# A change to a kernel

A Trainium2 kernel in Tile. Each change is traced through the code before it is run; then its result is given, and at the end why.

## The inputs

From the reference program:

~~~python
D_MODEL = 2048
BATCH = 1
SEQ = 512
DEPTH = 1
N_META = 16
CONV_K = 4
GDN_HEADS = 8
GDN_DK = 128
GDN_DV = 128
GDN_CHUNK = 64
GLA_HEADS = 4
GLA_DK = 128
GLA_DV = 256
GLA_CHUNK = 16
GLA_GATE_RANK = 16
GLA_GATE_NORMALIZER = 16.0
GDN_QK = GDN_HEADS * GDN_DK
GDN_V = GDN_HEADS * GDN_DV
GLA_QK = GLA_HEADS * GLA_DK
GLA_V = GLA_HEADS * GLA_DV
MIX_WIDTH = GDN_V + GLA_V
D_FF = -(-8 * D_MODEL // (3 * 256)) * 256
IN_SPLITS = (2 * GDN_QK + GDN_V, GDN_V, GDN_HEADS, GDN_HEADS, GLA_QK, GLA_QK, GLA_V, GLA_V, GLA_GATE_RANK)
D_IN = sum(IN_SPLITS)
IN_OFFSETS = tuple(int(i) for i in np.cumsum(IN_SPLITS)[:-1])
NORM_EPS = 1e-6
kernel_name = "hybrid_gdn_gla_meta_block"
_first_inputs = setup_inputs
_narrow_inputs = setup_inputs
~~~

The reference program's inputs, by name, type and shape:

~~~text
x: float32 [1, 512, 2048]
meta_tokens: float32 [16, 2048]
attn_norm_w: float32 [1, 2048]
w_in: float32 [1, 2048, 7200]
gdn_conv_w: float32 [1, 4, 3072]
gdn_a_log: float32 [1, 8]
gdn_dt_bias: float32 [1, 8]
gdn_norm_w: float32 [1, 128]
gla_gate_w2: float32 [1, 16, 512]
gla_gate_b: float32 [1, 512]
gla_norm_w: float32 [1, 256]
w_out: float32 [1, 2048, 2048]
ffn_norm_w: float32 [1, 2048]
w_gate: float32 [1, 2048, 5632]
w_up: float32 [1, 2048, 5632]
w_down: float32 [1, 5632, 2048]
final_norm_w: float32 [2048]
~~~

## The kernel

This version passes the check below. Parts that the changes do not touch are left out, as marked.

~~~python
import math
from contextlib import ExitStack
import concourse.bass as bass
import concourse.tile as tile
from concourse import mybir
from concourse.masks import make_identity
from concourse._compat import with_exitstack
F32 = mybir.dt.float32
F32R = mybir.dt.float32r
I32 = mybir.dt.int32
AF = mybir.ActivationFunctionType
ALU = mybir.AluOpType
AX = mybir.AxisListType.X
PSUM = bass.MemoryType.PSUM
DRAM = bass.MemoryType.DRAM
P = 128
D = 2048
KT = D // P
NM = 16
T = 512
NT = T // P
L = NM + T
HL = L // 2
DFF = 5632
# ... lines 25 to 32 left out
RAW = 2
WB = 3
DMA_NS = (500, 3500)
SEM_NS = 200
WARM = 9
ORDER = "q0 k0 a0 v0 q1 k1 v1 q2 k2 v2 q3 k3 v3 Q0 V0 V1 Q1 V2 V3 z0 z1 z2 z3 R0 R1 R2 R3"
ZC = 1
EAGER = 1
LATE = 3
SPARE = 2
LIM = 6500
SP_CONV = 2
SP_GLA = 2
SQ = 1
SG = 1
# ... lines 48 to 54 stand in the diff
class Clock:
    now = 0.0
    last = None
    dma = 0.0
    chain = 0.0
class Paced:
    def __init__(self, eng, clock, fixed, rate):
        self.eng, self.clock, self.fixed, self.rate = eng, clock, fixed, rate
        self.end = 0.0
    def __getattr__(self, name):
        f, ck = getattr(self.eng, name), self.clock
        def issue(*args, **kw):
            out = kw.get("out", args[0] if args else None)
            if name == "dma_start":
                ck.dma = max(ck.dma + DMA_NS[0], ck.chain + DMA_NS[1])
            elif self.rate is None:
                n = math.prod(out.shape[1:])
                cost = n / 2.4 * (1 if kw.get("rhs", out).dtype == F32R else 4) + 4
                ck.now += cost
                ck.chain = max(ck.chain, ck.now) + SEM_NS
            elif hasattr(out, "shape"):
                hop = SEM_NS - 60 if ck.last is not self else 0
                ck.last = self
                self.end = max(self.end, ck.now, ck.chain + hop) + self.fixed + math.prod(out.shape[1:]) / self.rate
                ck.chain = self.end + 60
# ... lines 80 to 86 left out
):
    nc = tc.nc
    clock = Clock()
    V, A, G, PE, SP = (Paced(*a) for a in (
        (nc.vector, clock, 80, 0.96), (nc.scalar, clock, 170, 1.4), (nc.gpsimd, clock, 200, 0.8),
        (nc.tensor, clock, 0, None), (nc.sync, clock, 0, 1.0)))
    mm = PE.matmul
    LN_EXP = "natural_log_exp_and_others"
    def pool(stack, name, **kw):
        return stack.enter_context(tc.tile_pool(name=name, bufs=kw.pop("bufs", 1), **kw))
# ... lines 97 to 99 left out
    psM = pool(ctx, "psM", bufs=4, space=PSUM)
# ... lines 101 to 108 left out
    def pm(name):
        return psM.tile([P, 512], F32, name=name, tag="m")
    live, promised = [0], [0]
    def ta(name, w=L):
        live[0] += 1
        return ar.tile([P, 536], F32, name=name, tag="a")[:, 0:w]
    def tb(name, dt=F32):
        return mx.tile([P, 2, P], dt, name=name, tag="b", bufs=TB)
    def two(ap):
        return ap.rearrange("p (h c) -> p h c", h=2)
# ... lines 119 to 127 stand in the diff
        clock.chain = clock.now
    def step(t):
        clock.chain = clock.now
        clock.dma = 0.0
        t[1] = math.inf
        try:
            t[1] = (next(t[0]) or 0) + max(clock.chain, clock.dma)
        except StopIteration:
            tasks.remove(t)
    def spawn(gen):
        tasks.append([gen, 0])
    def drain():
        while tasks:
            clock.now += 500
            tick()
    def need(ok):
        stop = clock.now + 1e6
        while not ok():
            assert clock.now < stop
            clock.now += 200
            tick()
    hooks = []
    flags = set()
    def until(f):
        while f not in flags:
            yield
    def free(n):
        live[0] -= n
    def room(n, spare):
        while live[0] + n > AR - spare:
            yield
    def room_now(n):
        promised[0] -= n
        need(lambda: live[0] + n <= AR)
    held = {}
    def acquire(tag, n=1):
        while held.get(tag, 0) >= n:
            yield
        held[tag] = held.get(tag, 0) + 1
    def release(tag):
        held[tag] -= 1
    granules = []
    state = {"dma": 0, "split": 0}
    def grow(i):
        while len(granules) <= i and jobs:
            next_job()
    def fetch(i, eng=A):
        grow(i)
        while state["dma"] <= min(i, len(granules) - 1):
            g = granules[state["dma"]]
            pl, tag, n = g.get("place", (None, "raw", RAW))
            g["raw"] = (pl or wp).tile([P, g["kk"], g["cols"]], F32, name="raw", tag=tag, bufs=n)
            for ap, c in g["loads"]:
                eng.dma_start(out=g["raw"][:, :, c:c + ap.shape[-1]], in_=ap)
            state["dma"] += 1
    def split(i):
        grow(i)
        while state["split"] <= min(i, len(granules) - 1):
            fetch(state["split"])
            g = granules[state["split"]]
            state["split"] += 1
            raw = g.pop("raw")
            if "split" in g:
                g["w"] = g["split"](raw)
# ... lines 192 to 195 left out
            A.copy(out=h, in_=raw)
            V.tensor_tensor(out=l, in0=raw, in1=h.bitcast(F32), op=ALU.subtract)
            g["w"] = (h, l)
    def run_granules(a, b):
        for i in range(a, b):
            g = granules[i]
            split(i + WB - 2)
            fetch(i + WB + RAW - 2)
            for n, u in enumerate(g["units"]):
                u(*g["w"])
                clock.chain = clock.now
                if n == (5 if hooks else 0):
                    split(i + WB - 1)
                if hooks:
                    hooks.pop(0)()
                else:
                    tick()
            split(i + WB - 1)
            g.pop("w", None)
            if g["after"]:
                g["after"]()
    A.preload_act_table_set(LN_EXP)
    ident = const.tile([P, P], F32, name="ident")
    make_identity(nc, ident)
    onesR = const.tile([P, P], F32R, name="onesR")
    ones = onesR.bitcast(F32)
    one_c = const.tile([P, 1], F32, name="one_c")
    V.memset(one_c, 1.0)
    V.tensor_copy(out=onesR, in_=one_c.to_broadcast([P, P]))
# ... lines 225 to 232 left out
    mt = [mx.tile([P, 4, 2, P], F32, name="nt", tag="nt", bufs=2).rearrange("p a b c -> p (a b c)") for _ in range(2)]
    A.dma_start(out=rowsA[96:112], in_=attn_w.rearrange("o (r c) -> (o r) c", c=P))
    A.dma_start(out=rowsA[112:128], in_=ffn_w.rearrange("o (r c) -> (o r) c", c=P))
    A.dma_start(out=rowsA[0:96], in_=conv_w.rearrange("o i (t c) -> (o i t) c", c=P))
    for g in range(2):
        A.dma_start(out=mt[g][0:NM], in_=meta[:, 1024 * g:1024 * g + 1024])
# ... lines 239 to 254 left out
    def t_consts():
        G.affine_select(out=tri, in_=ones, pattern=[[1, P]], compare_op=ALU.is_ge, fill=0.0, base=0,
                        channel_multiplier=-1)
        G.tensor_tensor(out=suR, in0=ones, in1=tri, op=ALU.subtract)
# ... lines 259 to 266 left out
        def blocks(dst, step, w):
            n, m = dst.shape[1:]
            G.affine_select(out=dst, in_=ones[:, 0:n * m].rearrange("p (n m) -> p n m", m=m),
                            pattern=[[-step, n], [0, m]], compare_op=ALU.is_ge, fill=0.0, base=0, channel_multiplier=1)
            G.affine_select(out=dst, in_=dst, pattern=[[step, n], [0, m]], compare_op=ALU.is_ge, fill=0.0,
# ... lines 272 to 278 left out
        SP.dma_start(out=rowsB[0:1], in_=gdn_w)
        SP.dma_start(out=rowsB[1:3], in_=gla_w.rearrange("o (r c) -> (o r) c", c=P))
        SP.dma_start(out=rowsB[3:7], in_=gate_b.rearrange("o (r c) -> (o r) c", c=P))
        SP.dma_start(out=alog_b, in_=a_log[0].partition_broadcast(P))
        SP.dma_start(out=dtb_b, in_=dt_bias[0].partition_broadcast(P))
        SP.dma_start(out=idd[0:32, :], in_=ident[0:32, 0:32])
        SP.dma_start(out=idd[32:33, :], in_=ident[64:65, 0:32])
        yield
        cps = pm("cps")
        PE.transpose(out=cps[:, 0:P], in_=rowsB, identity=ident)
        V.tensor_copy(out=colB, in_=cps[:, 0:8])
        flags.add("consts")
    def rstd_of(dst, ssq, n):
        A.activation(out=dst, in_=ssq, func=AF.Ln, bias=eps_c[0:ssq.shape[0]], scale=1.0 / n)
        A.activation(out=dst, in_=dst, func=AF.Exp, scale=-0.5)
    def row_bcast(*jobs):
        for _, cols, dg in jobs:
            n, t = cols.shape
            V.tensor_tensor(out=dg[0:n, 0:t * n].rearrange("p (t n) -> p t n", n=n),
                            in0=ident[0:n, None, 0:n].to_broadcast([n, t, n]),
                            in1=cols.unsqueeze(2).to_broadcast([n, t, n]), op=ALU.mult)
        yield
        for dst, cols, dg in jobs:
            n, t = cols.shape
            ps = pm("rb")
            mm(out=ps[:, 0:t * n], lhsT=ones[0:n, :], rhs=dg[0:n, 0:t * n], start=True, stop=True)
            V.tensor_copy(out=dst, in_=ps[:, 0:t * n])
# ... lines 306 to 311 left out
    ssq = const.tile([P, NT, 4], F32, name="ssq")
    ssm4 = const.tile([NM, 4], F32, name="ssm4")
    ssm = const.tile([NM, 1], F32, name="ssm")
    rs4 = const.tile([P, NT], F32, name="rs4")
    xq = [[ta(f"x{g}_{t}", 512) for t in range(NT)] for g in range(4)]
    def load_x(g):
        for t in range(NT):
            SP.dma_start(out=xq[g][t], in_=xv[:, t, 512 * g:512 * g + 512])
    def n_meta():
        mps = pm("mps")
        for k in range(KT):
            PE.transpose(out=mps[:, NM * k:NM * k + NM], in_=mt[k // 8][0:NM, P * (k % 8):P * (k % 8) + P],
                         identity=ident[0:NM, 0:NM])
        mtmp = flat(tb("mtmp")).rearrange("p (k c) -> p k c", c=NM)
        V.tensor_tensor(out=mtmp, in0=mps[:, 0:256].rearrange("p (k c) -> p k c", c=NM),
                        in1=aw.unsqueeze(2).to_broadcast([P, KT, NM]), op=ALU.mult)
        for i, n in enumerate((nA, nB)):
            A.copy(out=n[0][:, :, 0:NM], in_=mtmp[:, 8 * i:8 * i + 8, :])
            V.tensor_tensor(out=n[1][:, :, 0:NM], in0=mtmp[:, 8 * i:8 * i + 8, :],
                            in1=n[0][:, :, 0:NM].bitcast(F32), op=ALU.subtract)
    n_done = [0]
    def n_tile(k):
        ps = pm("xT")
        for t in range(NT):
            PE.transpose(out=ps[:, P * t:P * t + P], in_=xq[k // 4][t][:, P * (k % 4):P * (k % 4) + P],
                         identity=ident)
        h, l = nk(k)
        A.activation(out=h[:, NM:L], in_=ps, func=AF.Copy, scale=aw[:, k:k + 1])
        V.scalar_tensor_tensor(out=l[:, NM:L], in0=ps, scalar=aw[:, k:k + 1], in1=h[:, NM:L].bitcast(F32),
                               op0=ALU.mult, op1=ALU.subtract)
# ... lines 342 to 345 left out
        A.activation(out=junk(), in_=xq[g][t], func=AF.Square, accum_out=ssq[:, t, g:g + 1])
    def m_sq(g):
        A.activation(out=junk()[0:NM], in_=mt[g // 2][0:NM, 512 * (g % 2):512 * (g % 2) + 512], func=AF.Square,
                     accum_out=ssm4[:, g:g + 1])
    def t_norm():
        V.tensor_reduce(out=rs4, in_=ssq, axis=AX, op=ALU.add)
        V.tensor_reduce(out=ssm, in_=ssm4, axis=AX, op=ALU.add)
        rstd_of(rs4, rs4, D)
        rstd_of(ssm, ssm, D)
        yield
        yield from row_bcast((R1[:, 0:NM], ssm, mx.tile([P, L], F32, name="dg", tag="sg1", bufs=SG)),
                             (R1[:, NM:L], rs4, mx.tile([P, L], F32, name="dg", tag="sq", bufs=SQ)))
        flags.add("R1")
    w_in_v = w_in[0].rearrange("(k p) c -> p k c", p=P)
    def job(loads, evac, full=True, cols=256, mw=P, kk=4, after=None, mid=None, begin=None, hv=None):
# ... lines 361 to 363 left out
        def unit(ct, k, i):
            def f(wh, wl):
                if k == 0:
                    if ct == 0 and begin:
                        begin()
                    bank[ct] = [pd("dn") for _ in hv]
                w_h, w_l = (w[:, i, mw * ct:mw * ct + mw] for w in (wh, wl))
                need(lambda: k < n_done[0])
                n_h, n_l = nk(k)
                for lhs, mov, pi in ((w_h, n_h, 0), (w_h, n_l, 1), (w_l, n_h, 2)):
                    for hi, (a, b) in enumerate(hv):
                        mm(out=bank[ct][hi][0:mw, 0:b - a], lhsT=lhs, rhs=mov[:, a:b],
                           start=(k == 0 and pi == 0), stop=(k == KT - 1 and pi == 2))
                if k == KT - 1:
                    need(lambda: "R1" in flags)
# ... lines 379 to 381 left out
        for g in range(KT // kk):
            granules.append(dict(
                loads=[(w_in_v[:, kk * g:kk * g + kk, c0:c0 + w], c) for c0, w, c in loads], kk=kk, cols=cols,
                units=[unit(ct, kk * g + i, i) for ct in range(nct) for i in range(kk)],
                after=after if g == KT // kk - 1 else mid if g == KT // kk // 2 - 1 else None))
    def r1_evac(dst):
        def ev(ct, ps, a, b):
            V.tensor_tensor(out=dst[ct][:, a:b], in0=ps, in1=R1[0:ps.shape[0], a:b], op=ALU.mult)
# ... lines 390 to 401 left out
    def ab_job():
        hv = [(0, HL), (HL, L)]
        bank = []
        def split_ab(raw):
            w = wp.tile([P, 8, 64], F32R, name="wab", tag="wh", bufs=WB)
            A.copy(out=w[:, :, 0:32], in_=raw)
            V.tensor_tensor(out=w[:, :, 32:64], in0=raw, in1=w[:, :, 0:32].bitcast(F32), op=ALU.subtract)
            return (w,)
        def unit(k):
            def f(w):
                if k == 0:
                    bank.extend(pd("dn") for _ in hv)
                n_h, n_l = nk(k)
                for rows, mov, first in ((32, n_l, False), (64, n_h, False)) if k else ((64, n_h, True), (32, n_l, False)):
                    for ps, (a, b) in zip(bank, hv):
                        mm(out=ps[0:rows, 0:HL], lhsT=w[:, k % 8, 0:rows], rhs=mov[:, a:b], start=first,
                           stop=(k == KT - 1 and rows == 64))
                if k == KT - 1:
                    for ps, (a, b) in zip(bank, hv):
                        V.tensor_tensor(out=abT[:, a:b], in0=ps[0:64, 0:HL], in1=R1[0:64, a:b], op=ALU.mult)
                    spawn(t_ab())
            return f
        for g in range(2):
            granules.append(dict(
                loads=[(w_in_v[:, 8 * g:8 * g + 8, c0:c0 + 16], c) for c0, c in ((O_LO, 0), (O_A, 16))],
                kk=8, cols=32, split=split_ab, units=[unit(8 * g + i) for i in range(8)], after=None))
    def t_ab():
        yield from until("consts")
        V.memset(tokc, 0.0)
        ps = pm("abt")
# ... lines 432 to 435 left out
        V.tensor_copy(out=tokc[0:NM, 0, :], in_=halves[0:NM, 0, 0:32])
        V.tensor_copy(out=tokc[:, 1:NCH, :], in_=halves[:, 1:NCH, 0:32])
        V.tensor_tensor(out=tokc[0:NM, 0, :], in0=tokc[0:NM, 0, :], in1=halves[0:NM, 0, 32:64], op=ALU.add)
        V.tensor_tensor(out=tokc[:, 1:NCH, :], in0=tokc[:, 1:NCH, :], in1=halves[:, 1:NCH, 32:64], op=ALU.add)
        bc = lambda ap: ap[:, None, :].to_broadcast([P, NCH, GH])
        V.tensor_tensor(out=t1, in0=tokc[:, :, 16:24], in1=bc(dtb_b), op=ALU.add)
        yield
        A.activation(out=t2, in_=t1, func=AF.Abs)
        A.activation(out=t2, in_=t2, func=AF.Exp, scale=-1.0)
        A.activation(out=t2, in_=t2, func=AF.Ln, bias=one_c)
        A.activation(out=nea, in_=alog_b, func=AF.Exp)
        A.activation(out=bT, in_=tokc[:, :, 24:32], func=AF.Exp, scale=-1.0)
        yield
        V.scalar_tensor_tensor(out=t1, in0=t1, scalar=0.0, in1=t2, op0=ALU.max, op1=ALU.add)
        V.scalar_tensor_tensor(out=t1, in0=t1, scalar=-1.0, in1=bc(nea), op0=ALU.mult, op1=ALU.mult)
        V.tensor_tensor(out=gT, in0=t1, in1=rowm.unsqueeze(2).to_broadcast([P, NCH, GH]), op=ALU.mult)
        V.tensor_scalar(out=bT, in0=bT, scalar1=1.0, scalar2=None, op0=ALU.add)
        V.reciprocal(out=bT, in_=bT)
        V.tensor_copy(out=gTH, in_=gT)
        V.tensor_tensor(out=gTL, in0=gT, in1=gTH.bitcast(F32), op=ALU.subtract)
        yield
        ps = pm("gc")
        for i, m in enumerate((tri, su, ones)):
            mm(out=ps[:, 40 * i:40 * i + 40], lhsT=m, rhs=flat(gT), start=True, stop=True)
        A.activation(out=exg.rearrange("p i c h -> p (i c h)"), in_=ps[:, 0:120], func=AF.Exp)
        V.tensor_scalar(out=neg_egc, in0=exg[:, 0], scalar1=-1.0, scalar2=None, op0=ALU.mult)
# ... lines 462 to 465 left out
        A.activation(out=dst, in_=src, func=AF.Exp, scale=-1.0)
        A.activation(out=dst, in_=dst, func=AF.Ln, bias=one_c)
        A.activation(out=dst, in_=dst, func=AF.Exp, scale=-1.0)
# ... lines 469 to 473 left out
        V.tensor_tensor(out=t, in0=t, in1=sg, op=ALU.mult)
# ... lines 475 to 479 left out
        A.activation(out=sq, in_=t, func=AF.Square)
        A.copy(out=sH, in_=sq)
        V.tensor_tensor(out=sL, in0=sq, in1=sH.bitcast(F32), op=ALU.subtract)
# ... lines 483 to 504 left out
        A.activation(out=acc, in_=pre[:, o:L], func=AF.Copy, scale=colA[:, t:t + 1])
# ... lines 506 to 639 left out
        SP.dma_start(out=ym, in_=dy[32:34, 0:32].rearrange("x s c -> s x c"))
        yield
        V.transpose(out=flat(xc), in_=flat(yc))
# ... lines 643 to 756 left out
    def t_norm_o(tiles):
        ps = None
        for i, t in enumerate(tiles):
# ... lines 760 to 762 left out
            if i == 0:
                ps = pm("on")
            for pi, sq in enumerate(pair):
                mm(out=ps, lhsT=onesR, rhs=sq, start=(i == 0 and pi == 0), stop=(i == len(tiles) - 1 and pi == 1))
            if i < len(tiles) - 1:
                release("sq")
        rstd_of(rs, ps, P * len(tiles))
# ... lines 770 to 775 left out
    def gate_job(base, j, **kw):
        def begin():
            room_now(2)
            zss[base, j] = [ta("zt", T) for _ in range(2)]
        def ev(ct, ps, a, b):
            V.tensor_tensor(out=zss[base, j][ct], in0=ps, in1=R1[:, a:b], op=ALU.mult)
        kw.setdefault("after", lambda: flags.add(("z", base, j)))
        job([((O_Z if base == 0 else O_LR) + 256 * j, 256, 0)], ev, full=False, begin=begin, **kw)
    def t_gate(base, j):
        yield from until(("z", base, j))
        zs = zss.pop((base, j))
        for z in zs:
            yield from t_silu(z, T)
        for i in range(2):
# ... lines 790 to 792 left out
            SP.dma_start(out=mixd[base + 2 * j + i], in_=om)
            yield
        free(4)
        flags.add(("mix", base, j))
    lqk, lvs = {}, {}
    def gla_qk_job(j):
        def beginq():
            room_now(4)
            lqk[j] = [ta("lq", T) for _ in range(2)], [ta("lk") for _ in range(2)]
# ... lines 802 to 807 left out
        job([(O_LK + 256 * j, 256, 0)], evk, after=lambda: flags.add(("lk", j)))
    def gla_v_job(h):
        def begin():
            room_now(2)
            lvs[h] = [ta("lv") for _ in range(2)]
        def ev(ct, ps, a, b):
            V.tensor_tensor(out=lvs[h][ct][:, a:b], in0=ps, in1=R1[:, a:b], op=ALU.mult)
        job([(O_LV + 256 * h, 256, 0)], ev, begin=begin, after=lambda: flags.add(("lv", h)))
    def t_gla(h):
        yield from until(("lk", h // 2))
        if h > 0:
            yield from until(("levels", h - 1))
# ... lines 820 to 823 left out
        for o in (0, 32):
            SP.dma_start(out=w2h[o:o + NM], in_=w2[0, :, DK * h:DK * h + DK])
# ... lines 826 to 830 left out
        for a, b in ((0, HL), (HL, L)):
            ps = pm("lg")
            mm(out=ps[:, 0:HL], lhsT=w2h, rhs=abT[0:48, a:b], start=True, stop=True)
# ... lines 834 to 836 left out
        A.activation(out=e, in_=e, func=AF.Exp, scale=-1.0)
        A.activation(out=e, in_=e, func=AF.Ln, bias=one_c)
        yield
        V.tensor_tensor(out=F, in0=F, in1=e, op=ALU.subtract)
# ... lines 841 to 844 left out
        ps = pm("sc")
        for c in range(4):
            mm(out=ps[:, P * c:P * c + P], lhsT=kx[:, P * c:P * c + P], rhs=q[:, P * c:P * c + P],
               start=True, stop=True)
        V.tensor_tensor(out=scv, in0=ps.rearrange("p (c x) -> p c x", x=P),
                        in1=ident[:, None, :].to_broadcast([P, 4, P]), op=ALU.mult)
# ... lines 851 to 855 left out
        while s <= 64:
# ... lines 857 to 869 left out
            scored = clock.chain
            Fa, Ga = bv(F[:, lo:L]), bv(Gx[:, lo:L])
            nb = (L - lo) // (2 * s)
            G.tensor_tensor(out=Ga[:, :, 0, :], in0=Ga[:, :, 0, :],
                            in1=Fa[:, :, 1, s - 1:s].to_broadcast([P, nb, s]), op=ALU.add)
            G.tensor_tensor(out=Fa[:, :, 1, :], in0=Fa[:, :, 1, :],
                            in1=Fa[:, :, 0, s - 1:s].to_broadcast([P, nb, s]), op=ALU.add)
            summed, clock.chain = clock.chain, scored
            yield
            ps = pm("sc")
            for c in range(4):
                mm(out=ps[:, 64 * c:64 * c + 64], lhsT=(kx if s == 1 else ks)[:, P * c:P * c + P],
                   rhs=qe[:, 64 * c:64 * c + 64], start=True, stop=True)
            V.copy_predicated(scv.rearrange("p c (n two s) -> p c n two s", two=2, s=s)[:, :, :, 1, :],
                              cv(lm[s])[:, None, :, :].to_broadcast([P, 4, 64 // s, s]).bitcast(I32),
                              ps[:, 0:256].rearrange("p (c n s) -> p c n s", c=4, s=s))
            s *= 2
            clock.chain = max(clock.now, summed)
            yield
        tot = mx.tile([P, 4], F32, name="tot", tag="tot", bufs=2)
        A.activation(out=tot, in_=F[:, NM + P - 1:L:P], func=AF.Exp, scale=1.0 / 16.0)
        A.activation(out=Gx, in_=Gx, func=AF.Exp, scale=1.0 / 16.0)
        A.activation(out=F[:, NM:L], in_=F[:, NM:L], func=AF.Exp, scale=1.0 / 16.0)
        V.tensor_tensor(out=k, in0=k, in1=Gx, op=ALU.mult)
        V.tensor_tensor(out=q, in0=q, in1=F[:, NM:L], op=ALU.mult)
# ... lines 895 to 897 left out
        flags.add(("levels", h))
        yield from until(("lv", h))
        v = lvs.pop(h)
# ... lines 901 to 903 left out
        def by_token(c):
            n, o = CS[c], CO[c]
            pt = pm("lT")
            for i, t in enumerate((k, v[0], v[1])):
                PE.transpose(out=pt[0:n, P * i:P * i + P], in_=t[:, o:o + n], identity=ident)
# ... lines 909 to 915 left out
        for c in range(NCH):
            n, o = CS[c], CO[c]
            kt, vf = tok.pop(c)
            if c > 0:
                po = pm("lo")
                for i in range(2):
                    mm(out=po[:, P * i:P * i + P], lhsT=S[:, P * i:P * i + P], rhs=q[:, o - NM:o - NM + P],
                       start=True, stop=False)
                    mm(out=po[:, P * i:P * i + P], lhsT=vf[:, P * i:P * i + P], rhs=sc[:, o - NM:o - NM + P],
                       start=False, stop=True)
            if c < NCH - 1:
                pu = pm("lu")
                mm(out=pu[:, 0:256], lhsT=kt[0:n, 0:P], rhs=vf[0:n], start=True, stop=True)
# ... lines 929 to 940 left out
        spawn(t_gate(8, h))
    sMA, sH, sMB = ExitStack(), ExitStack(), ExitStack()
    mH, mL = [None] * KT, [None] * KT
    def mix_tile(k, pl, stage):
        h, l = (pl.tile([P, T], F32R, name=f"m{q}{k}") for q in "HL")
        SP.dma_start(out=stage, in_=mixd[k])
        def f():
            A.copy(out=h, in_=stage)
            V.tensor_tensor(out=l, in0=stage, in1=h.bitcast(F32), op=ALU.subtract)
            mH[k], mL[k] = h, l
        return f
    def mix_tiles(ks, pl, stage, done):
        pend = []
        ks = list(ks)
        while ks or pend:
            while ks and len(pend) < 3:
                k = ks.pop(0)
                pend.append((mix_tile(k, pl, stage()), clock.now + DMA_NS[1]))
                clock.dma = 0.0
            f, t = pend.pop(0)
            while clock.now < t:
# ... lines 962 to 965 left out
    def low_done():
# ... lines 967 to 973 left out
        spawn(t_mixA())
    jobs = ORDER.split()
    tiles = dict(q=2, k=2, v=2, a=0, Q=4, V=2, z=2, R=2)
    def next_job():
        gates = [o for o in jobs if o[0] in "zR"]
        ready = [o for o in gates if (("scanned", int(o[1]), ZC) if o[0] == "z" else ("levels", int(o[1]))) in flags]
# ... lines 980 to 982 left out
        elif others and (not ready or live[0] + promised[0] + tiles[others[0][0]] <= AR - SPARE):
# ... lines 984 to 991 left out
        elif o[0] == "a":
            ab_job()
        elif o[0] == "Q":
            gla_qk_job(j)
        elif o[0] == "V":
            gla_v_job(j)
        else:
            gate_job(0 if o[0] == "z" else 8, j, **(dict() if jobs else dict(mid=low_done)))
        if not jobs:
            state["in"] = len(granules)
            granules.extend(rest)
    w_out_v = w_out[0].rearrange("(k p) c -> p k c", p=P)
    hbox = {}
    def tok_major(banks, wv, kbase, ktot, cb, pairs, done, new, used=lambda k: None):
        for g in range(ktot // 2):
            def unit(t, i, g=g):
                def f(wh, wl):
# ... lines 1009 to 1012 left out
                    need(lambda: pairs(k))
                    hi, lo = pairs(k)
                    for pi, (lhs, mov) in enumerate(((hi, wh), (lo, wh), (hi, wl))):
                        mm(out=banks[t], lhsT=lhs[:, ts], rhs=mov[:, i, :],
                           start=(k == 0 and pi == 0), stop=(k == ktot - 1 and pi == 2))
                    if t == NT - 1:
# ... lines 1019 to 1022 left out
            granules.append(dict(
                loads=[(wv[:, kbase + 2 * g:kbase + 2 * g + 2, 512 * cb:512 * cb + 512], 0)], kk=2, cols=512,
                units=[unit(t, i) for t in range(NT) for i in range(2)], after=None))
    places = []
    def place():
        pl, tag = places.pop(0)
        return pl.tile([P, T], F32R, name="pl", tag=tag), (pl, tag)
    def t_places(n):
        while len(places) < n:
# ... lines 1032 to 1034 left out
    ssh = const.tile([P, NT, 4], F32, name="ssh")
    s1c = const.tile([P, NT], F32, name="s1c")
    r2c = const.tile([P, NT], F32, name="r2c")
    R2 = R1[:, 0:T]
    hd = dram.tile([P, NT, D], F32, name="hd", tag="hd", bufs=1)
    def junk2():
        return hbox["st"].tile([P, T], F32, name="jk", tag="jk", bufs=3)
    def wo_done(t, cb, ps):
        need(lambda: ("h", cb) in flags)
        hv = hbox["h"][cb][t]
        V.tensor_tensor(out=hv, in0=hv, in1=ps, op=ALU.add)
        A.activation(out=junk2(), in_=hv, func=AF.Square, accum_out=ssh[:, t, cb:cb + 1])
    def t_h(cb):
        h = hbox["h"][cb] = [hbox["hq"].tile([P, T], F32, name="h", tag=f"h{cb % 2}{t}") for t in range(NT)]
        for t in range(NT):
            A.dma_start(out=h[t], in_=xv[:, t, T * cb:T * cb + T])
            if t % 2:
                yield
        flags.add(("h", cb))
    B = [None] * (KT // 2)
    def t_scale():
        s = s1c
        rstd_of(s, ssh[:, :, 0], T)
        dg = hbox["dg"] = hbox["up"].tile([P, NT, P], F32, name="dgs", tag="dgs")
# ... lines 1059 to 1064 stand in the diff
        yield
        if cb == 0:
            yield from t_scale()
        for j in (2 * cb, 2 * cb + 1):
            bt = hbox["up"].tile([P, 4, 256], F32, name="bt", tag="t4", bufs=2)
            for i in range(2):
                k = 2 * j + i
                ps = pm("hT")
                c = 128 * (k % 4)
                for t in range(NT):
# ... lines 1075 to 1096 stand in the diff
        if cb >= 2:
            places.extend((hbox["hq"], f"h{cb % 2}{t}") for t in range(NT))
# ... lines 1099 to 1112 stand in the diff
    n_wo = len(granules)
    w_gate_v = w_gate[0].rearrange("(k p) c -> p k c", p=P)
    w_up_v = w_up[0].rearrange("(k p) c -> p k c", p=P)
    w_dn_v = w_down[0].rearrange("(k p) c -> p k c", p=P)
    KD = DFF // P
    NU = DFF // 128
# ... lines 1119 to 1126 stand in the diff
            f()
    def split_up(raw):
        r = raw.rearrange("p (j q) (m c) -> p j (q m) c", q=2, m=2)
        a21, a11, a22, a12 = (r[:, :, i, :] for i in range(4))
        up = hbox["up"]
        ah = up.tile([P, 2, 3, P], F32R, name="ah", tag="ah", bufs=UB)
        al = up.tile([P, 2, 3, P], F32R, name="al", tag="al", bufs=UB)
        sh = wp.tile([P, 2, 4, P], F32R, name="sh", tag="wh", bufs=WB)
# ... lines 1135 to 1140 stand in the diff
        last_split()
        between()
# ... lines 1143 to 1151 stand in the diff
                + [(sh[:, j, i, :], sl[:, j, i, :]) for i in range(4)] for j in range(2)],
    PRODUCTS = (((5, 5), (2, 1)), ((3, 6), (4, 4)), ((1, 3), (6, 2)), ((0, 0),))
    sgs = {}
    def up_block(n):
        banks = []
        wv, c0 = (w_gate_v, w_up_v)[n % 2], 256 * (n // 2)
        def evac():
            def two_(ps):
                return ps.rearrange("p (a b) -> p a b", a=2)
            if n % 2 == 0:
                need(lambda: "R2" in flags)
                sgs[0] = hbox["up"].tile([P, 4, 256], F32, name="sg", tag="t4", bufs=2)
            cu = sgs[0] if n % 2 == 0 else hbox["up"].tile([P, 4, 256], F32, name="up", tag="t4", bufs=2)
            p1 = hbox["up"].tile([P, 1, 256], F32, name="p1", tag="p1")
# ... lines 1166 to 1168 left out
            V.tensor_tensor(out=cu[:, 0:4:3, :], in0=p1.to_broadcast([P, 2, 256]), in1=two_(ba), op=ALU.add)
            yield
            V.tensor_tensor(out=cu[:, 1:3, :], in0=cu[:, 0:1, :].to_broadcast([P, 2, 256]), in1=two_(bb), op=ALU.add)
# ... lines 1172 to 1176 left out
            if n % 2 == 0:
                V.tensor_tensor(out=cu, in0=cu, in1=R2.unsqueeze(1).to_broadcast([P, 2, T]), op=ALU.mult)
# ... lines 1179 to 1181 left out
            else:
                V.tensor_tensor(out=cu, in0=cu, in1=sgs[0].rearrange("p (m h) c -> p m (h c)", m=2), op=ALU.mult)
                SP.dma_start(out=actd[n - 1:n + 1].rearrange("k p t -> p k t"), in_=cu)
            yield
        def at_end():
            steps = evac()
            late.extend([lambda: next(steps)] * 5)
        for g in range(4):
            def unit(i, b, g=g):
                def f(w):
# ... lines 1192 to 1198 stand in the diff
                        (wh, wl), x_ = w[i][wi], B[j][bi][0]
                        out = banks[b][:, 256 * half:256 * half + 256]
                        for pi, (lhs, mov) in enumerate(((wh, x_[:, 0:256]), (wh, x_[:, 256:512]), (wl, x_[:, 0:256]))):
                            mm(out=out, lhsT=lhs, rhs=mov, start=(j == 0 and half == 0 and pi == 0),
                               stop=(j == KT // 2 - 1 and half == len(PRODUCTS[b]) - 1 and pi == 2))
                    if n == NU - 1 and b == 3:
                        places.extend(p_ for _, p_ in B[j])
                return f
            granules.append(dict(
                loads=[(wv[:, 4 * g:4 * g + 4, c0:c0 + 256], 0)], kk=4, cols=256, split=split_up,
                units=[unit(i, b) for i in range(2) for b in range(4)],
                after=at_end if g == 3 else None))
# ... lines 1211 to 1216 stand in the diff
    ov = out.rearrange("b (t p) d -> p (b t) d", p=P)
# ... lines 1218 to 1224 stand in the diff
        h, fwb = hbox["hf"], hbox["fwb"]
        dn_done(t, cb, ps)
        hv = h[:, t, 512 * cb:512 * cb + 512]
        A.activation(out=junk2(), in_=hv, func=AF.Square, accum_out=ssf[:, t, cb:cb + 1])
        r = rf[:, t:t + 1]
        if cb == 3:
            V.tensor_reduce(out=r, in_=ssf[:, t, :], axis=AX, op=ALU.add)
            rstd_of(r, r, D)
        V.tensor_tensor(out=hv, in0=hv, in1=fwb[:, 512 * cb:512 * cb + 512], op=ALU.mult)
        if cb == 3:
            for c, eng in ((0, V), (1, A), (2, V), (3, A)):
                hv = h[:, t, 512 * c:512 * c + 512]
                if eng is V:
                    V.tensor_scalar(out=hv, in0=hv, scalar1=r, scalar2=None, op0=ALU.mult)
                else:
                    A.activation(out=hv, in_=hv, func=AF.Copy, scale=r)
                SP.dma_start(out=ov[:, t, 512 * c:512 * c + 512], in_=hv)
# ... lines 1242 to 1254 stand in the diff
            yield from t_places(2)
            (h, ph), (l, pl) = place(), place()
            A.copy(out=h, in_=raw)
            V.tensor_tensor(out=l, in0=raw, in1=h.bitcast(F32), op=ALU.subtract)
            dst[key] = h, l, ph, pl
            yield
    kb = [sum(KBLK[:i]) for i in range(len(KBLK) + 1)]
    LK = kb[-2]
    for k0, k1 in zip(kb[:-2], kb[1:-1]):
        def used(k, k0=k0):
            places.extend(acts[k0 + k][2:])
        for cb in range(4):
            tok_major({}, w_dn_v, k0, k1 - k0, cb, lambda k, k0=k0: (k0 + k in acts) and acts[k0 + k][0:2], dn_done,
                      lambda: pd("dwn"), used if cb == 3 else lambda k: None)
    def run_last():
        for t in range(NT):
            ts = slice(P * t, P * t + P)
            for cb in range(4):
                ps = pm("dwn")
                for k in range(LK, KD):
                    wh, wl = lw[k, cb][0:2]
                    hi, lo = acts[k][0:2]
                    for pi, (lhs, mov) in enumerate(((hi, wh), (lo, wh), (hi, wl))):
                        mm(out=ps, lhsT=lhs[:, ts], rhs=mov, start=(k == LK and pi == 0),
                           stop=(k == KD - 1 and pi == 2))
                dn_last(t, cb, ps)
    rest = granules[:]
    granules.clear()
    with tc.manual_schedule():
        load_x(0)
        fetch(0, SP)
        load_x(1)
        fetch(1, SP)
        load_x(2)
        load_x(3)
        warm = pm("warm")
        ones_w = mx.tile([P, L], F32R, name="ones_w", tag="sqH", bufs=SQ)[:, 0:512]
        V.tensor_copy(out=ones_w, in_=one_c.to_broadcast([P, 512]))
        for _ in range(WARM):
            mm(out=warm, lhsT=onesR, rhs=ones_w, start=True, stop=True)
        clock.now = clock.chain = 0.0
        cps = pm("cps")
        PE.transpose(out=cps[:, 0:P], in_=rowsA, identity=ident)
        V.tensor_copy(out=colA, in_=cps[:, 0:P])
# ... lines 1299 to 1304 left out
        squares_left = [lambda g=g, t=t: x_sq(g, t) for g in range(4) for t in range(NT)]
        squares_left[8:8] = [lambda g=g: m_sq(g) for g in range(4)]
        for k in range(4, KT):
            hooks.append(lambda k=k: n_tile(k))
            hooks.append(lambda n=2 if k < 12 else 1: [squares_left.pop(0)() for _ in range(n) if squares_left])
        def start():
            while squares_left:
                squares_left.pop(0)()
            free(16)
            for t in [t_norm(), t_consts()] + [t_pair(j) for j in range(4)]:
                spawn(t)
            tick()
        hooks.append(start)
        for h in range(LH):
            spawn(t_gla(h))
        i = 0
        while jobs or i < state["in"]:
            run_granules(i, i + 1)
            i += 1
        n_in = state["in"]
        run_granules(n_in, n_in + 1)
# ... lines 1326 to 1334 left out
        hbox["up"] = pool(sU, "up")
        hbox["h"] = {}
        for g in up_granules[2::3]:
            g["place"] = (hbox["up"], "raw", 1)
        places.extend((n2p, f"n{i}") for i in range(N2S))
        def t_mixB():
            yield from mix_tiles(range(8, KT), mixB, junk2, lambda: None)
            yield from t_h(0)
            yield 5000
            yield from t_h(1)
        mix_pool = lambda k: hbox["mixA"] if k < 8 else mixB
        spawn(t_mixB())
# ... lines 1347 to 1368 stand in the diff
        drain()
        run_last()
        sH.close()
        sMA.close()
_INS = ['x', 'meta_tokens', 'attn_norm_w', 'w_in', 'gdn_conv_w', 'gdn_a_log', 'gdn_dt_bias', 'gdn_norm_w',
        'gla_gate_w2', 'gla_gate_b', 'gla_norm_w', 'w_out', 'ffn_norm_w', 'w_gate', 'w_up', 'w_down',
        'final_norm_w']
_OUTS = [((1, T, D), 'float32')]
def kernel(**inputs):
# ... lines 1378 to 1384 left out
    for name in _INS:
        a = _np.ascontiguousarray(inputs[name])
        arrays[f"in_{name}_dram"] = a
        args.append(nc.dram_tensor(f"in_{name}_dram", a.shape, _mybir.dt.from_np(a.dtype), kind="ExternalInput").ap())
    for i, (shape, dtype) in enumerate(_OUTS):
        dt = _mybir.dt.from_np(_np.dtype(dtype))
        args.append(nc.dram_tensor(f"out_{i}_dram", shape, dt, kind="ExternalOutput").ap())
# ... lines 1392 to 1396 left out
~~~

## The check

Each version is built for the chip and then run in the instruction-level simulator with its race detector on. The run must end, and the outputs must be finite and agree with the reference within bounds. A version can fail by a data race, a semaphore race, a deadlock, NaN or inf, wrong values, a read of memory that it has not written, or a refusal by the build. The simulator fills memory that was never written with NaN and refuses most reads of bytes that still belong to an earlier tile. Tile gives a tile its slot at its first write; tiles of one tag take their slots in the order in which the code first writes them, while other ready work may be reordered; a deadlock over slots is found when the kernel is built. The race detector takes semaphore waits and drains, with what follows from them, as order. Queue order serves between TensorE's matmuls and transposes, except in the row-tile case below; on another engine it does not order a compute instruction's write after an earlier compute instruction's read, whatever the distance. It also counts as data races, when nothing orders them, two engines on one PSUM bank and 32-partition quadrant, reads included; two matmuls from different row tiles of one tiling mode into one bank and quadrant; and two Pool instructions in which different Q7 cores both read or both write the same 16 partitions, the cores being counted from each operand's start partition. A wait on an engine's compute instruction covers its earlier compute instructions. Most reads of SBUF or PSUM bytes last written under another tensor's name are refused, padding included.

## Change 1, to the kernel above

~~~diff
--- before.py
+++ after.py
@@ -48,7 +48,7 @@
 INV = 2
 PTB = 8
 UB = 3
-N2S = 20
+N2S = 21
 KBLK = (12, 12, 10, 6, 4)
 CS = [NM] + [P] * 4
 CO = [0] + [NM + P * i for i in range(4)]
@@ -119,9 +119,10 @@
     def flat(ap):
         return ap.rearrange("p a b -> p (a b)")
     tasks = []
+    lim = [LIM]
     def tick():
         for t in list(tasks):
-            if max(V.end, A.end) > clock.now + LIM:
+            if max(V.end, A.end) > clock.now + lim[0]:
                 break
             if t[1] <= clock.now:
                 step(t)
@@ -1059,6 +1060,21 @@
         V.tensor_tensor(out=dg, in0=ident[:, None, :].to_broadcast([P, NT, P]),
                         in1=s.unsqueeze(2).to_broadcast([P, NT, P]), op=ALU.mult)
         yield
+    def norm_steps():
+        V.tensor_reduce(out=r2c, in_=ssh, axis=AX, op=ALU.add)
+        V.reciprocal(out=s1c, in_=s1c)
+        rstd_of(r2c, r2c, D)
+        yield
+        dg = junk2()
+        V.tensor_tensor(out=r2c, in0=r2c, in1=s1c, op=ALU.mult)
+        V.tensor_tensor(out=dg.rearrange("p (t n) -> p t n", n=P), in0=ident[:, None, :].to_broadcast([P, NT, P]),
+                        in1=r2c.unsqueeze(2).to_broadcast([P, NT, P]), op=ALU.mult)
+        ps = pm("rb")
+        mm(out=ps, lhsT=ones, rhs=dg, start=True, stop=True)
+        yield
+        V.tensor_copy(out=R2, in_=ps)
+        flags.add("R2")
+        yield
     def t_n2(cb):
         h = hbox["h"][cb]
         yield from acquire("n2")
@@ -1075,22 +1091,39 @@
                     mm(out=ps[:, P * t:P * t + P], lhsT=h[t][:, c:c + P], rhs=hbox["dg"][:, t, :], start=True, stop=True)
                 A.activation(out=bt[:, 2 * i:2 * i + 2, :], in_=ps, func=AF.Copy, scale=fw[:, k:k + 1])
             b12, b11, b22, b21 = (bt[:, i, :] for i in range(4))
-            yield
+            if j == KT // 2 - 2:
+                norm = norm_steps()
+                next(norm)
+            elif j == KT // 2 - 1:
+                next(norm)
+                flags.add("hT")
+            yield
+            if j == KT // 2 - 1:
+                next(norm)
             rt = hbox["up"].tile([P, 4, 256], F32, name="rt", tag="t4", bufs=2)
             q, r1, r2, r3 = (rt[:, i, :] for i in range(4))
-            V.tensor_tensor(out=r1, in0=b11, in1=b12, op=ALU.subtract)
-            V.tensor_tensor(out=r2, in0=b22, in1=r1, op=ALU.subtract)
-            V.tensor_tensor(out=q, in0=b21, in1=r2, op=ALU.subtract)
-            V.scalar_tensor_tensor(out=r3, in0=b22, scalar=-1.0, in1=b12, op0=ALU.mult, op1=ALU.subtract)
             yield from t_places(7)
             pl = [place() for _ in range(7)]
-            todo = list(zip(pl, (b11, b21, b22, q, r1, r2, r3)))
-            for part in (todo[:3], todo[3:]):
-                for (p_, _), src in part:
+            tiles_ = dict(zip(("b11", "b21", "b22", "q", "r1", "r2", "r3"), zip(pl, (b11, b21, b22, q, r1, r2, r3))))
+            def high(*names):
+                for n in names:
+                    (p_, _), src = tiles_[n]
                     A.copy(out=p_[:, 0:256], in_=src)
-                for (p_, _), src in part:
+            def low(*names):
+                for n in names:
+                    (p_, _), src = tiles_[n]
                     V.tensor_tensor(out=p_[:, 256:512], in0=src, in1=p_[:, 0:256].bitcast(F32), op=ALU.subtract)
-                yield
+            high("b11", "b21", "b22")
+            V.tensor_tensor(out=r1, in0=b11, in1=b12, op=ALU.subtract)
+            V.scalar_tensor_tensor(out=r3, in0=b22, scalar=-1.0, in1=b12, op0=ALU.mult, op1=ALU.subtract)
+            V.tensor_tensor(out=r2, in0=b22, in1=r1, op=ALU.subtract)
+            high("r1", "r3", "r2")
+            low("b11")
+            V.tensor_tensor(out=q, in0=b21, in1=r2, op=ALU.subtract)
+            high("q")
+            low("b21", "b22", "r1", "r3", "r2", "q")
+            clock.chain = max(V.end, A.end)
+            yield
             B[j] = pl
         for t in range(NT):
             SP.dma_start(out=hd[:, t, T * cb:T * cb + T], in_=h[t])
@@ -1099,14 +1132,6 @@
         release("n2")
         if cb < 2:
             yield from t_h(cb + 2)
-        if cb == 3:
-            V.tensor_reduce(out=r2c, in_=ssh, axis=AX, op=ALU.add)
-            rstd_of(r2c, r2c, D)
-            V.reciprocal(out=s1c, in_=s1c)
-            V.tensor_tensor(out=r2c, in0=r2c, in1=s1c, op=ALU.mult)
-            yield
-            yield from row_bcast((R2, r2c, junk2()))
-            flags.add("R2")
     for cb in range(4):
         tok_major({}, w_out_v, 0, KT, cb, lambda k: mH[k] and (mH[k], mL[k]), wo_done, lambda: pd("wo"),
                   wo_used if cb == 3 else lambda k: None)
@@ -1119,8 +1144,10 @@
     actd = dram.tile([KD, P, T], F32, name="actd", tag="actd", bufs=1)
     late = []
     def between():
+        clock.chain = clock.now
         if late:
             late.pop(0)()
+            clock.chain = clock.now
     def last_split():
         f = hbox.pop("split", None)
         if f:
@@ -1135,6 +1162,7 @@
         sl = wp.tile([P, 2, 4, P], F32R, name="sl", tag="wl", bufs=WB)
         s = up.tile([P, 2, 4, P], F32, name="us", tag="us", bufs=2)
         A.copy(out=ah, in_=r[:, :, 1:4, :])
+        clock.chain = clock.now
         V.tensor_tensor(out=s[:, :, 0:2, :], in0=r[:, :, 1:3, :], in1=r[:, :, 0:1, :].to_broadcast([P, 2, 2, P]),
                         op=ALU.subtract)
         between()
@@ -1143,9 +1171,12 @@
         V.tensor_tensor(out=s[:, :, 2, :], in0=s[:, :, 1, :], in1=a11, op=ALU.add)
         between()
         V.tensor_tensor(out=s[:, :, 3, :], in0=a12, in1=s[:, :, 2, :], op=ALU.subtract)
+        clock.chain = clock.now
         A.copy(out=sh, in_=s)
+        clock.chain = clock.now
         def low():
             V.tensor_tensor(out=al, in0=r[:, :, 1:4, :], in1=ah.bitcast(F32), op=ALU.subtract)
+            clock.chain = clock.now
             V.tensor_tensor(out=sl, in0=s, in1=sh.bitcast(F32), op=ALU.subtract)
         hbox["split"] = low
         return [[(ah[:, j, i, :], al[:, j, i, :]) for i in range(3)]
@@ -1192,7 +1223,7 @@
                     j = 2 * g + i
                     if j == 0:
                         if n == 1 and b == 0:
-                            need(lambda: "R2" in flags)
+                            need(lambda: "hT" in flags)
                         banks.append((pd if n % 2 == 0 else pm)("ub"))
                     need(lambda: B[j])
                     for half, (wi, bi) in enumerate(PRODUCTS[b]):
@@ -1211,6 +1242,8 @@
     for n in range(NU):
         up_block(n)
     up_granules = granules[n_wo:]
+    up_granules[0:8] = [up_granules[i] for i in (0, 1, 2, 4, 5, 6, 3, 7)]
+    granules[n_wo:] = up_granules
     n_up = len(granules)
     ssf = const.tile([P, NT, 4], F32, name="ssf")
     rf = const.tile([P, NT], F32, name="rf")
@@ -1218,7 +1251,7 @@
     acts = {}
     lw = {}
     def dn_done(t, cb, ps):
-        need(lambda: "h" in flags)
+        need(lambda: ("hf", cb) in flags)
         hv = hbox["hf"][:, t, 512 * cb:512 * cb + 512]
         V.scalar_tensor_tensor(out=hv, in0=ps, scalar=r2c[:, t:t + 1], in1=hv, op0=ALU.mult, op1=ALU.add)
     def dn_last(t, cb, ps):
@@ -1242,13 +1275,18 @@
     def t_stream(what):
         pend = []
         what = list(what)
+        def load(eng):
+            src, dst, key = what.pop(0)
+            raw = junk2()
+            eng.dma_start(out=raw, in_=src)
+            pend.append((raw, dst, key, clock.now + DMA_NS[1]))
+            clock.dma = 0.0
+        for _ in range(3):
+            load(SP)
+        yield from until("up")
         while what or pend:
             while what and len(pend) < 3:
-                src, dst, key = what.pop(0)
-                raw = junk2()
-                A.dma_start(out=raw, in_=src)
-                pend.append((raw, dst, key, clock.now + DMA_NS[1]))
-                clock.dma = 0.0
+                load(A)
             raw, dst, key, t = pend.pop(0)
             while clock.now < t:
                 yield
@@ -1347,22 +1385,32 @@
         for cb in range(4):
             run_granules(n_in + max(1, 8 * cb), n_in + 8 * cb + 8)
             spawn(t_n2(cb))
+        lim[0] = 4 * LIM
         run_granules(n_in + n_wo, n_in + n_up - 4)
-        spawn(t_stream([(actd[k], acts, k) for k in range(LK)]
-                       + [(actd[k], acts, k) for k in range(LK, KD)]
+        spawn(t_stream([(actd[k], acts, k) for k in range(KD)]
                        + [(w_dn_v[:, k, 512 * cb:512 * cb + 512], lw, (k, cb)) for cb in range(4) for k in range(LK, KD)]))
-        run_granules(n_in + n_up - 4, n_in + n_up)
+        tick()
+        run_granules(n_in + n_up - 4, n_in + n_up - 2)
+        flags.add("up")
+        run_granules(n_in + n_up - 2, n_in + n_up)
         while late:
             late.pop(0)()
         sU.close()
+        lim[0] = LIM
         dp = pool(sH, "dp")
         h = hbox["hf"] = dp.tile([P, NT, D], F32, name="hf")
         fwb = hbox["fwb"] = dp.tile([P, D], F32, name="fwb")
+        def load_h(cb, eng):
+            for t in range(NT):
+                eng.dma_start(out=h[:, t, 512 * cb:512 * cb + 512], in_=hd[:, t, 512 * cb:512 * cb + 512])
+            flags.add(("hf", cb))
         def t_hf():
-            for cb in range(4):
-                A.dma_start(out=h[:, :, 512 * cb:512 * cb + 512], in_=hd[:, :, 512 * cb:512 * cb + 512])
+            load_h(0, SP)
+            while len(acts) < KBLK[0]:
                 yield
-            flags.add("h")
+            for cb in range(1, 4):
+                load_h(cb, A)
+                yield 5000
             A.dma_start(out=fwb, in_=final_w.partition_broadcast(P))
         spawn(t_hf())
         run_granules(n_in + n_up, len(granules))
~~~

### Trace

Step 1. The diff in order.
- `N2S = 21`: one more `n{i}` tag in `n2p`, a [P, 512] place of 2 KiB per partition.
- `lim[0]` replaces `LIM` in `tick`: pacing of code order only.
- `norm_steps`: the R2 work, split in three; touches `ssh`, `s1c`, `r2c`, one `jk` tile, one `psM` tile `rb`, and `R2`.
- `t_n2`: norm steps at j = 6 and 7, flag "hT", new order of `high`/`low` copies; tags `t4` and the places. The old cb == 3 tail is removed.
- `between`, `split_up`: only `clock.chain` assignments.
- The wait of `n == 1 and b == 0` moves from "R2" to "hT".
- The first eight up granules are reordered 0,1,2,4,5,6,3,7.
- `dn_done` waits for ("hf", cb); `t_stream` loads three tiles on SP first, then waits for "up"; `t_hf` loads h in per-(t, cb) pieces.

Step 2. Places. Up to j = 2, 7·3 = 21 places are taken, exactly N2S. `wo_used` is left out, so the later supply cannot be formed here; the change adds one place and removes none. B[7] still draws its seven after `places.extend` of cb = 2. More supply cannot starve `t_places`. The pool grows by 2 KiB; the total cannot be formed from printed lines.

Step 3. Are `norm_steps` inputs complete? `t_n2(3)` is spawned after `run_granules(... n_in + 8 * 3 + 8)`, whose `wo_done` writes `ssh[:, t, 3]`. j = 6 exists only for cb = 3, since `j in (2 * cb, 2 * cb + 1)` and KT // 2 - 2 = 6. All 16 columns are written. `V.reciprocal(out=s1c...)` overwrites s1c, whose only printed other reader is `t_scale` at cb = 0, which ran earlier. Arithmetic: r2c = rstd · (1/s1c), as before. Swapping `rstd_of` and `reciprocal` touches different tensors.

Step 4. Generator counts. At j = 6 the first `next` ends at yield 1; at j = 7 the second ends at yield 2 after the matmul; after the task's own yield the third copies R2, adds the flag and stops at yield 3. No StopIteration escapes. `norm` survives from j = 6 to 7, as both are in one generator.

Step 5. Operands of the broadcast. `dg = junk2()` is [128, 512] F32, viewed as (4, 128); `ones` is the F32 view of `onesR`; output is 512 fp32, one bank. VectorE reads one PSUM input in `V.tensor_copy(out=R2, in_=ps)`. This equals the old `row_bcast` with n = 128, t = 4. Legal.

Step 6. Can "hT" let n = 1 take all psM slots while `rb` is open? psM has 4 slots. The flag is set after `rb`'s matmul; all eight hT transposes' tiles have their A reads issued by then. Units b = 0, 1, 2 take three slots and b = 3 is a fifth tile if the R2 copy is not yet issued. Roughly, the step ends 1.8 µs short of its resume time and three units add 6·110.7 ns each, 2.0 µs, so the copy tends to come before b = 3; VectorE backlog could delay it. Then the matmul of b = 3 waits for the copy. That copy needs only the `rb` matmul, which precedes on PE, and no VectorE work before it reads a `ub` bank of n = 1: the evacuation follows g = 3, whose `need(lambda: B[j])` for j = 7 follows the third `next`. No cycle forms.

Step 7. Does anything else need psM after "hT"? `t_n2(3)` allocates no `pm` after `rb`, and earlier `t_n2` tasks are finished because of `acquire("n2")`. The old wait on R2 guarded that same use. R2's readers: the evacuation has `need(lambda: "R2" in flags)`, and B[7] implies the flag.

Step 8. Granule order. New sequence: n0g0, n0g1, n0g2, n1g0, n1g1, n1g2, n0g3, n1g3. Each n has its own `banks` list, g0 still comes first (j = 0 start) and g3 last (j = 7 stop). n = 0 uses `pd`, n = 1 `pm`, so open groups occupy different banks. `granules[n_wo:] = up_granules` precedes `n_up` and `rest`, and the `[2::3]` placement uses the reordered list, so raw slots still follow position.

Step 9. Evacuation queue. n = 0 ends at position 6 and appends five steps. Position 7's split calls `between()` three times: steps 1–3. n = 1 then appends five. Position 8 starts with n = 2 taking a `pd` slot, before steps 4 and 5 are issued inside that granule's split. Whether step 4 still reads a bank depends on lines left out. If it does, PE waits on a VectorE or ScalarE read whose inputs are finished groups of n = 0; the work in front of it is a split whose wh/wl slots were last used by earlier PE units. It drains. The queue is FIFO, so `sgs[0]` of n = 0 is written before n = 1 multiplies by it. By position 10 the queue is empty, and n = 3 takes `pm` at position 12.

Step 10. `t4` with two buffers. In `t_n2`, `rt` is first written after `high("b11", ...)` reads bt; the order bt, rt, bt, rt stays. No `sg` tile can slip between, since it needs B[7]. `r1 = b11 - b12`, `r3 = -b22 - b12`, `r2 = b22 - r1`, `q = b21 - r2` match the former formulas; q is copied high after being computed. Every one of the seven names gets one `high` and one `low` before `B[j] = pl`, and the list order (b11, b21, b22, q, r1, r2, r3) is unchanged, so PRODUCTS indices hold.

Step 11. `t_stream`. The three early `junk2()` tiles read actd[0..2], written by blocks 0–3, long evacuated. They fill the three `jk` slots; no `jk` writer outside `t_stream` is printed until `dn_last`. Could actd[42] or [43] be loaded before its store is in the code? That needs about 40 processed tiles at two places each, while only two granules and the `late` flush remain; places do not allow 80. The flag "up" is added unconditionally between run_granules calls, so the wait ends.

Step 12. `t_hf`. cb = 0 is loaded without condition. cb 1–3 wait for `len(acts) >= 12`; the first down block has 12 tiles and at cb = 0 its units need each of them through `pairs(k)`, so the condition holds before cb = 1's `dn_done`. That `need` advances `clock.now` by 200 per trip, and `yield 5000`, with the four loads before it, costs 50 trips against a cap of 5000. The `hd` columns were stored by all four `t_n2` tasks; cb = 3's stores follow B[7] with no yield. Tile orders the DMA read after the DMA write by semaphore, which the Trainium skill's DMA page ("Two DMAs through the same engine are not ordered") says is required. `fwb` is loaded before `run_last`, because `drain()` empties the tasks. Nothing printed reads the old flag "h".

Step 13. Pacing edits. `lim[0] = 4 * LIM` and the `clock.chain` writes change when tasks are stepped. Each data use traced here is behind a flag, `B[j]`, `acts`, a slot or the `drain()` before `run_last`, so a different interleaving keeps the values.

Step 14. Weighing. No fault is certain. Possible ones are SBUF space for the 21st place, and slot order around `rb` and the early n = 2 banks. The riskiest new access is the R2 copy out of `rb` while n = 1 fills psM; it is closed by the third `next(norm)` coming before `B[j] = pl`, which n = 1's evacuation needs. The forecast is a pass.

Verdict before the run: it passes the check (chance of passing: 83 in 100).

### Result

The version passed the check.

## Why change 1 passed

A near version deadlocked:

~~~text
DeadlockException: Deadlock detected!
Tile rb_11189 (needed by I-11190, InstMatmult from kernel.py::80) is waiting for a slot of tag 'm' of pool 'psM' (bufs=4); all of that tag's slots are held by ub_10937, ub_10956, ub_10963, ub_10970.
If the tiles on a line above must be live at the same time, raise bufs= for their tag or give some of them another tag.
  line 1427, in kernel: with _tile.TileContext(nc) as tc:
~~~

From that version to this one (the hunks that bear on the fault; one other is left out):

~~~diff
--- before.py
+++ after.py
@@ -1061,12 +1061,19 @@
                         in1=s.unsqueeze(2).to_broadcast([P, NT, P]), op=ALU.mult)
         yield
-    def t_r2():
+    def norm_steps():
         V.tensor_reduce(out=r2c, in_=ssh, axis=AX, op=ALU.add)
+        V.reciprocal(out=s1c, in_=s1c)
         rstd_of(r2c, r2c, D)
-        V.reciprocal(out=s1c, in_=s1c)
+        yield
+        dg = junk2()
         V.tensor_tensor(out=r2c, in0=r2c, in1=s1c, op=ALU.mult)
-        yield
-        yield from row_bcast((R2, r2c, junk2()))
+        V.tensor_tensor(out=dg.rearrange("p (t n) -> p t n", n=P), in0=ident[:, None, :].to_broadcast([P, NT, P]),
+                        in1=r2c.unsqueeze(2).to_broadcast([P, NT, P]), op=ALU.mult)
+        ps = pm("rb")
+        mm(out=ps, lhsT=ones, rhs=dg, start=True, stop=True)
+        yield
+        V.tensor_copy(out=R2, in_=ps)
         flags.add("R2")
+        yield
     def t_n2(cb):
         h = hbox["h"][cb]
@@ -1085,7 +1092,13 @@
                 A.activation(out=bt[:, 2 * i:2 * i + 2, :], in_=ps, func=AF.Copy, scale=fw[:, k:k + 1])
             b12, b11, b22, b21 = (bt[:, i, :] for i in range(4))
+            if j == KT // 2 - 2:
+                norm = norm_steps()
+                next(norm)
+            elif j == KT // 2 - 1:
+                next(norm)
+                flags.add("hT")
             yield
             if j == KT // 2 - 1:
-                flags.add("hT")
+                next(norm)
             rt = hbox["up"].tile([P, 4, 256], F32, name="rt", tag="t4", bufs=2)
             q, r1, r2, r3 = (rt[:, i, :] for i in range(4))
@@ -1120,6 +1133,4 @@
         if cb < 2:
             yield from t_h(cb + 2)
-        if cb == 3:
-            yield from t_r2()
     for cb in range(4):
         tok_major({}, w_out_v, 0, KT, cb, lambda k: mH[k] and (mH[k], mL[k]), wo_done, lambda: pd("wo"),
~~~

The place closest to breaking is psM, tag "m", four slots, shared by `rb` and the four `ub` banks of n = 1. In the near version `t_r2` ran after the whole of `t_n2(3)`, while "hT" was already set at j = 7. Units b = 0 to 3 of n = 1 therefore took all four slots first, and then `rb` was written. The message names exactly this: `rb_11189` waits, with `ub_10937`, `ub_10956`, `ub_10963` and `ub_10970` holding the tag. Those banks are freed only by n = 1's evacuation, which needs n = 1's later matmuls. These stand behind the `rb` matmul in TensorE's written order, which `tc.manual_schedule()` keeps (that link is read from the code).

In this version the second `next(norm)` writes `rb` before `flags.add("hT")`, and n = 1 cannot take a bank before `need(lambda: "hT" in flags)` passes. So `rb` is first in line. Its copy comes with the third `next(norm)`, before `B[j] = pl`. At worst the b = 3 bank waits for that copy, which needs nothing from n = 1. In the original kernel the wait on "R2" gave the same protection. The deciding rule, slots given at first write in code order, is Tile's; the message shows the held slots.

On a chip. No chip run of this version is shown, and a pass in the simulator leaves that open.

The trace in hindsight. The forecast was right, by the real cause: step 6 decided it, with steps 7 and 14. Step 6, "all eight hT transposes' tiles", is loosely worded: eight is the number of transposing matmuls at j = 7, and they fill two `hT` tiles; each `t_n2(cb)` writes four `hT` tiles, 16 over four calls. Step 9, "By position 10 the queue is empty", is false: seven steps are left after position 7, four after 8, one after 9, so one remains on entering position 10 and goes in its split. Neither touches the verdict. Steps 2 and 11 lean on left-out supply lines, step 9 on the left-out evacuation, and step 6's timing is an estimate. The pass settles, for this build, the space of the 21st place, the supply of places and the early n = 2 banks.

To carry over. When a wait on a flag is moved earlier, check that every other tile of the same PSUM tag that the waiting group's completion depends on is first written before the flag is set, and that its reader needs nothing from that group.
